# A change to a kernel

A Trainium2 kernel in Tile. Each change is traced through the code before it is run; then its result is given, and at the end why.

## The inputs

From the reference program:

~~~python
D_MODEL = 1024
BATCH = 1
SEQ = 256
DEPTH = 2
N_EVEN = (DEPTH + 1) // 2
N_ODD = DEPTH // 2
NSA_HEADS = 8
NSA_KV_HEADS = 2
NSA_GROUP = NSA_HEADS // NSA_KV_HEADS
NSA_HEAD_DIM = 64
CMP_BLOCK = 32
CMP_STRIDE = 16
SLC_BLOCK = 64
SLC_TOP_N = 16
SLC_LOCAL = 2
WINDOW = 512
Q_BLOCK = 128
FORCED_SCORE = 1e6
GDN_HEADS = 4
GDN_HEAD_DIM = 128
GDN_CONV = 4
GDN_CHUNK = 64
POOL_SIZES = (2, 4, 8, 16)
POOL_GROUP = D_MODEL // 4
D_FF = 2816
N_EXPERTS = 8
TOP_K = 2
D_FF_EXPERT = 3584
ROPE_THETA = 10000.0
LN_EPS = 1e-5
NORM_EPS = 1e-6
DN_ALPHA = (2 * DEPTH) ** 0.25
DN_BETA = (8 * DEPTH) ** -0.25
NSA_Q = NSA_HEADS * NSA_HEAD_DIM
NSA_KV = NSA_KV_HEADS * NSA_HEAD_DIM
NSA_GATES = 3 * NSA_HEADS
GDN_W = GDN_HEADS * GDN_HEAD_DIM
IN_SPLITS = (NSA_Q,) + (NSA_KV,) * 6 + (NSA_GATES,) + (GDN_W,) * 4 + (GDN_HEADS, GDN_HEADS)
D_IN = sum(IN_SPLITS)
D_MIX = NSA_Q + GDN_W
kernel_name = "hybrid_nsa_gdn_pool_moe"
F32 = jnp.float32
~~~

The reference program's inputs, by name, type and shape:

~~~text
x: float32 [1, 256, 1024]
ev_w_in: float32 [1, 1024, 3360]
ev_cmp_pe_k: float32 [1, 32, 64]
ev_cmp_w_k: float32 [1, 32, 64, 64]
ev_cmp_pe_v: float32 [1, 32, 64]
ev_cmp_w_v: float32 [1, 32, 64, 64]
ev_conv_w: float32 [1, 4, 1536]
ev_a_log: float32 [1, 4]
ev_dt_bias: float32 [1, 4]
ev_gdn_norm: float32 [1, 128]
ev_w_out: float32 [1, 1024, 1024]
ev_ln1_g: float32 [1, 1024]
ev_ln1_b: float32 [1, 1024]
ev_ffn_wg: float32 [1, 1024, 2816]
ev_ffn_wu: float32 [1, 1024, 2816]
ev_ffn_wd: float32 [1, 2816, 1024]
ev_ln2_g: float32 [1, 1024]
ev_ln2_b: float32 [1, 1024]
od_pool_w: float32 [1, 4, 256, 256]
od_pool_scale: float32 [1, 1024]
od_ln1_g: float32 [1, 1024]
od_ln1_b: float32 [1, 1024]
od_router_w: float32 [1, 1024, 8]
od_exp_wg: float32 [1, 8, 1024, 3584]
od_exp_wu: float32 [1, 8, 1024, 3584]
od_exp_wd: float32 [1, 8, 3584, 1024]
od_ln2_g: float32 [1, 1024]
od_ln2_b: float32 [1, 1024]
~~~

## The kernel

This version passes the check below. Parts that the changes do not touch are left out, as marked.

~~~python
import math
from contextlib import ExitStack, contextmanager
from types import SimpleNamespace
import numpy as np
import concourse.bass as bass
import concourse.tile as tile
from concourse import mybir
from concourse._compat import with_exitstack
F32 = mybir.dt.float32
F32R = mybir.dt.float32r
I32 = mybir.dt.int32
BF16 = mybir.dt.bfloat16
AF = mybir.ActivationFunctionType
OP = mybir.AluOpType
AX = mybir.AxisListType
PSUM = bass.MemoryType.PSUM
P = 128
S = 256
TT = S // P
D = 1024
KT = D // P
NH, NKV, HD = 8, 2, 64
NCMP, CSTRIDE = 15, 16
GH = 4
CH = 64
DFF = 2816
NE = 8
DFE = 3584
ALPHA = 4.0 ** 0.25
LN_EPS = 1e-5
NORM_EPS = 1e-6
RSQRT_SEED = 0x5F3759DF - (1 << 22) - (1 << 31)
BIG = 1e30
POOL_SIZES = (2, 4, 8, 16)
STG = 2048
HALF = STG // 2
FIRST = 600000
C = 96
ROUNDS = -(-S // C)
def _constants():
# ... lines 41 to 43 left out
    same = (col // CH) == (row // CH)
# ... lines 45 to 51 left out
    def table(pos):
        ang = (pos.astype(np.float32)[:, None] * inv[None, :]).astype(np.float32).astype(np.float64)
        c, s = np.cos(ang), np.sin(ang)
        return np.concatenate([c, c], 1), np.concatenate([-s, s], 1)
# ... lines 56 to 74 left out
    for b in (2, 4, 8, 16, 32):
        m = np.arange(HD) // b
        lv.append(((col // (2 * b)) == m[None, :]) & ((col // b) % 2 == 1))
    parts["lx"] = np.concatenate(lv, 1) * 1.0
    offs, mats, o = {}, [], 0
    for k, v in parts.items():
        offs[k] = (o, v.shape[1])
        o += v.shape[1]
        mats.append(np.broadcast_to(v, (P, v.shape[1])))
    consts = np.ascontiguousarray(np.concatenate(mats, 1).astype(np.float32))
    t = np.arange(S)
# ... lines 86 to 89 left out
        bands += [m[:P, :P], m[P:, P:], m[:P, P:P + 16]]
    bands = np.ascontiguousarray(np.concatenate(bands, 1).astype(np.float32))
    return consts, offs, bands
CONSTS, OFFS, BANDS = _constants()
@with_exitstack
def hybrid_kernel(ctx, tc, consts, bands, x, ev_w_in, ev_cmp_pe_k, ev_cmp_w_k, ev_cmp_pe_v, ev_cmp_w_v, ev_conv_w,
                  ev_a_log, ev_dt_bias, ev_gdn_norm, ev_w_out, ev_ln1_g, ev_ln1_b, ev_ffn_wg, ev_ffn_wu,
                  ev_ffn_wd, ev_ln2_g, ev_ln2_b, od_pool_w, od_pool_scale, od_ln1_g, od_ln1_b, od_router_w,
                  od_exp_wg, od_exp_wu, od_exp_wd, od_ln2_g, od_ln2_b, out):
    nc = tc.nc
    V, A, T, DMA = nc.vector, nc.scalar, nc.tensor, nc.sync
    persist = ctx.enter_context(tc.tile_pool(name="persist", bufs=1))
    wpool = ctx.enter_context(tc.tile_pool(name="wpool", bufs=4))
    stage_a = ctx.enter_context(tc.tile_pool(name="stage_a", bufs=4))
    ps_tp = ctx.enter_context(tc.tile_pool(name="ps_tp", bufs=2, space=PSUM))
    gone = [0]
    @contextmanager
    def urgent(offset):
        with tc.high_priority(offset - gone[0]):
            first = tc.cur_priority
            yield
            gone[0] += tc.cur_priority - first
    stages = [(stage_a, 4)]
    ring = []
    def stage_tile():
        if not ring:
            for pool, n in stages:
                ring.extend([pool] * n)
        return ring.pop(0).tile([P, STG], F32, name="stg", tag="stg")
    def halves(t, b):
        return r3(t[:, :HALF], b), r3(t[:, HALF:], b)
    def bank(name, pool=None):
        return (pool or ps_mm).tile([P, 512], F32, name=name, tag="bank")
    def r3(ap, b):
        return ap.rearrange("p (a b) -> p a b", b=b)
    def wchunk(loads, b, after=None):
        st = stage_tile()
        width = sum(n for _, n in loads)
        o = 0
        a = None
        for src, n in loads:
            assert src.shape[0] == P
            k = src.shape[1]
            assert n == src.shape[2]
            a = k
            DMA.dma_start(out=r3(st[:, :k * b], b)[:, :, o:o + n], in_=src)
            o += n
        assert o == b
        parts = []
        step = max(1, a // 2) if a * b > HALF else a
        for a0 in range(0, a, step):
            n = step * b
            wh = wpool.tile([P, HALF], F32R, name="wh", tag="wh")
            wl = wpool.tile([P, HALF], F32R, name="wl", tag="wl", bufs=4)
            src = st[:, a0 * b:a0 * b + n]
            with tc.high_priority(100000):
                split(wh[:, :n], wl[:, :n], src, after)
            h3, l3 = r3(wh[:, :n], b), r3(wl[:, :n], b)
            parts += [(h3[:, i], l3[:, i]) for i in range(step)]
        return parts
    def split(hi, lo, src, after=None):
        if after is None:
            A.copy(out=hi, in_=src)
        else:
            A.activation(hi, src, AF.Copy, scale=after)
        V.tensor_tensor(out=lo, in0=src, in1=hi.bitcast(F32), op=OP.subtract)
    def mm3(acc, lh, ll, rh, rl, first, last):
        T.matmul(acc, lhsT=ll, rhs=rh, start=first, stop=False)
        T.matmul(acc, lhsT=lh, rhs=rl, start=False, stop=False)
        T.matmul(acc, lhsT=lh, rhs=rh, start=False, stop=last)
    def krows(w):
        return w.rearrange("(k p) n -> p k n", p=P)
    def bcast_rows(v, n):
        return bass.AP(tensor=v.tensor, offset=v.offset, ap=[[0, P], [1, n]])
    def rsqrt(pool, v, scale, eps, shape, tag):
        t = pool.tile(shape, F32, name=tag + "t", tag=tag + "t")
        y = pool.tile(shape, F32, name=tag + "y", tag=tag + "y")
        z = pool.tile(shape, F32, name=tag + "z", tag=tag + "z")
        V.tensor_scalar(t, v, 0.5 * scale, 0.5 * eps, op0=OP.mult, op1=OP.add)
        V.tensor_scalar(y.bitcast(I32), t.bitcast(I32), -0.5, float(RSQRT_SEED), op0=OP.mult, op1=OP.add)
        for _ in range(3):
            if shape[1] == 1:
                V.scalar_tensor_tensor(z, y, y, t, op0=OP.mult, op1=OP.mult)
            else:
                V.tensor_tensor(out=z, in0=y, in1=y, op=OP.mult)
                V.tensor_tensor(out=z, in0=z, in1=t, op=OP.mult)
            V.scalar_tensor_tensor(y, z, -1.5, y, op0=OP.add, op1=OP.mult)
        return y
    def residual_norm(pool, t, accs, g, b, tmp, alpha=ALPHA, y=None, sums=None, mid=None, then=None):
        r = xt[:, t, :] if y is None else y
        sm_ = pool.tile([P, 2], F32, name="lnsm", tag="lnsm") if sums is None else sums
        if sums is None:
            for nb in range(2):
                xs_ = r[:, nb * 512:(nb + 1) * 512]
                V.scalar_tensor_tensor(xs_, xs_, alpha, accs[nb], op0=OP.mult, op1=OP.add, accum_out=sm_[:, nb:nb + 1])
        V.tensor_scalar(sm_[:, 0:1], sm_[:, 0:1], sm_[:, 1:2], -1.0 / D, op0=OP.add, op1=OP.mult)
        junk = pool.tile([P, D], BF16, name="lnjk", tag="lnjk", bufs=1)
        vs = pool.tile([P, 1], F32, name="lnvs", tag="lnvs")
        A.activation(junk, r, AF.Square, bias=sm_[:, 0:1], accum_out=vs)
        V.scalar_tensor_tensor(tmp, r, sm_[:, 0:1], g, op0=OP.add, op1=OP.mult)
        if mid is not None:
            mid()
        rstd = rsqrt(pool, vs, 1.0 / D, LN_EPS, [P, 1], "lnr")
        if then is not None:
            then(rstd)
        for nb in range(2):
            hs_ = slice(nb * 512, (nb + 1) * 512)
            V.scalar_tensor_tensor(r[:, hs_], tmp[:, hs_], rstd, b[:, hs_], op0=OP.mult, op1=OP.add)
        return rstd
    def load_pair(v1, v2, t=None):
        t = stage_tile() if t is None else t
        DMA.dma_start(out=t[:, :D], in_=bcast_rows(v1, D))
        DMA.dma_start(out=t[:, D:], in_=bcast_rows(v2, D))
        return t[:, :D], t[:, D:]
    def load_vec(pool, v, tag, n=D):
        t = pool.tile([P, n], F32, name=tag, tag=tag)
        DMA.dma_start(out=t, in_=bcast_rows(v, n))
        return t
    NCON, NKEEP = consts.shape[1], OFFS["rc"][0]
    keep = persist.tile([P, NKEEP], F32, name="keep")
    DMA.dma_start(out=keep[:, :P], in_=consts[:, :P])
    xt = persist.tile([P, TT, D], F32, name="xt")
# ... lines 212 to 214 left out
    def cst(name, rows=P):
        o, n = OFFS[name]
        return keep[:rows, o:o + n] if o < NKEEP else con[:rows, o - NKEEP:o - NKEEP + n]
    ident = cst("ident")
    def transpose_x(src, hi, lo, t, f32=None):
        for g in range(KT // 4):
            tp = bank("xtp", ps_tp)
            for j in range(4):
                k = 4 * g + j
                T.transpose(tp[:, j * P:(j + 1) * P], src[:, k * P:(k + 1) * P], ident)
            v = r3(tp, P)
            sl = (slice(None), slice(4 * g, 4 * g + 4), slice(t * P, (t + 1) * P))
            if f32 is not None:
                A.copy(out=f32[:, 4 * g:4 * g + 4, :], in_=v)
            else:
                split(hi[sl], lo[sl], v)
    front = ExitStack()
    fps = ExitStack()
    ps_mm = fps.enter_context(tc.tile_pool(name="ps_fm", bufs=3, space=PSUM))
    ps_g = fps.enter_context(tc.tile_pool(name="ps_g", bufs=3, space=PSUM))
    fp = front.enter_context(tc.tile_pool(name="front", bufs=1, side="right"))
    fw = front.enter_context(tc.tile_pool(name="fwork", bufs=2, side="right"))
    con = fp.tile([P, NCON - NKEEP], F32, name="con")
    xh = fp.tile([P, KT, S], F32R, name="xh")
    xl = fp.tile([P, KT, S], F32R, name="xl")
    w_in = krows(ev_w_in[0])
    for t in range(TT):
        transpose_x(xt[:, t, :], xh, xl, t)
    gatew = wchunk([(w_in[:, :, 1280:1304], 24), (w_in[:, :, 3352:3360], 8)], 32)
    cwr = fp.tile([48, P], F32, name="cwr")
    DMA.dma_start(out=cwr, in_=ev_conv_w[0].rearrange("j (b p) -> (j b) p", p=P))
    dtb = load_vec(fp, ev_dt_bias[0], "dtb", GH)
    alog = load_vec(fp, ev_a_log[0], "alog", GH)
    kw = [wchunk([(w_in[:, :, 1816:2072], 256)], 256)]
    DMA.dma_start(out=con, in_=consts[:, NKEEP:])
    kw.append(wchunk([(w_in[:, :, 2072:2328], 256)], 256))
    gnorm = load_vec(fp, ev_gdn_norm[0], "gnorm", P)
    DMA.dma_start(out=keep[:, P:], in_=consts[:, P:NKEEP])
    pek = fp.tile([16, 2, P], F32, name="pek")
    DMA.dma_start(out=pek[:, 0], in_=ev_cmp_pe_k[0].rearrange("(a b) d -> a (b d)", b=2))
    DMA.dma_start(out=pek[:, 1], in_=ev_cmp_pe_v[0].rearrange("(a b) d -> a (b d)", b=2))
    tp = bank("cwt", ps_tp)
    T.transpose(tp[:, :48], cwr, cst("ident", 48)[:, :48])
    cw = fp.tile([P, 48], F32, name="cw")
    A.copy(out=cw, in_=tp[:, :48])
    h4 = [P, GH, P]
    sm = [P, TT, GH]
    def col4(ap):
        return ap[:, :, None].to_broadcast(h4)
    def row4(ap):
        return ap[:, None, :].to_broadcast(h4)
    def gt(name, t):
        return fp.tile(h4, F32, name=f"{name}{t}", tag=f"{name}{t}")
    def conv_proj(kind, loaded=None):
        ys = fp.tile([P, GH, S], F32, name="ys%d" % kind)
        for c in range(2):
            c0 = 1304 + kind * 512 + c * 256
            wc = loaded[c] if loaded else wchunk([(w_in[:, :, c0:c0 + 256], 256)], 256)
            for b in range(2):
                h = 2 * c + b
                bi = kind * 4 + h
                acc = bank("accg")[:, :S]
                for k in range(KT):
                    mm3(acc, wc[k][0][:, b * P:(b + 1) * P], wc[k][1][:, b * P:(b + 1) * P], xh[:, k, :], xl[:, k, :],
                        k == 0, k == KT - 1)
                y = ys[:, h, :]
                with tc.high_priority(100):
                    A.activation(y, acc, AF.Copy, scale=cw[:, 36 + bi:37 + bi])
                    for j, s in ((2, 1), (1, 2), (0, 3)):
                        V.scalar_tensor_tensor(y[:, s:], acc[:, :S - s], cw[:, j * 12 + bi:j * 12 + bi + 1], y[:, s:],
                                               op0=OP.mult, op1=OP.add)
        A.activation(ys, ys, AF.Silu)
        return ys
    tok, gd = {(i, t): gt("tok%d" % i, t) for i in (1, 2) for t in range(TT)}, {0: {}, 1: {}}
    E = SimpleNamespace()
    ss = fp.tile([P, 2, TT, GH], F32, name="ss")
    def tokens(kind, ys):
        for t in range(TT):
            tp = r3(bank("gtp", ps_g), P)
            for h in range(GH):
                T.transpose(tp[:, h, :], ys[:, h, t * P:(t + 1) * P], ident)
            if kind == 2:
                V.tensor_tensor(out=tok[2, t], in0=tp, in1=col4(E.betar[:, t, :]), op=OP.mult)
                continue
            for h in range(GH):
                jk = fw.tile([P, P], BF16, name="jk", tag="jk", bufs=1)
                A.activation(jk, tp[:, h, :], AF.Square, accum_out=ss[:, kind, t, h:h + 1])
            if kind == 1:
                A.copy(out=tok[1, t], in_=tp)
    acc = bank("accs")[:32, :S]
    for k in range(KT):
        mm3(acc, *gatew[k], xh[:, k, :], xl[:, k, :], k == 0, k == KT - 1)
    smT = fp.tile([32, S], F32, name="smT")
    A.copy(out=smT, in_=acc)
    tp = bank("smt", ps_tp)
    for t in range(TT):
        T.transpose(tp[:, t * 32:(t + 1) * 32], smT[:, t * P:(t + 1) * P], cst("ident", 32)[:, :32])
    small = fp.tile([P, TT, 32], F32, name="small")
    A.copy(out=small, in_=r3(tp[:, :64], 32))
    sg = fp.tile([P, TT, 28], F32, name="sg")
    beta = sg[:, :, 24:28]
    gg = fp.tile(sm, F32, name="gg")
    with tc.high_priority(300):
# ... lines 318 to 320 left out
        nea = fp.tile([P, GH], F32, name="nea")
        A.activation(nea, alog, AF.Exp)
        ad = fp.tile(sm, F32, name="ad")
        V.tensor_tensor(out=ad, in0=small[:, :, 28:32], in1=dtb[:, None, :].to_broadcast(sm), op=OP.add)
        u1 = fp.tile(sm, F32, name="u1")
        V.scalar_tensor_tensor(u1, ad, -1.0, ad, op0=OP.mult, op1=OP.max)
        A.activation(u1, u1, AF.Exp, scale=-1.0)
        w1 = fp.tile(sm, F32, name="w1")
        V.tensor_scalar(w1, u1, 1.0, None, op0=OP.add)
        lnw = fp.tile(sm, F32, name="lnw")
        A.activation(lnw, w1, AF.Ln)
        V.tensor_scalar(w1, w1, -1.0, None, op0=OP.add)
        z0 = fp.tile(sm, F32, name="z0")
# ... lines 334 to 345 left out
        gcl = fp.tile([P, TT, 8], F32, name="gcl")
# ... lines 347 to 349 left out
    for t in range(TT):
        gr = r3(bank("gr", ps_g), P)
        for h in range(GH):
            T.matmul(gr[:, h, :], lhsT=gg[:, t, h:h + 1].to_broadcast([P, P]), rhs=cst("ucum"), start=True,
                     stop=True)
# ... lines 355 to 360 left out
        A.activation(d2, d2, AF.Exp)
        egr.append(e)
        dec.append(d1)
        dect.append(d2)
    ekd = fp.tile(sm, F32, name="ekd")
    V.tensor_tensor(out=ekd, in0=gcl[:, :, 4:8], in1=gc, op=OP.subtract)
    A.activation(ekd, ekd, AF.Exp)
    beg = fp.tile(sm, F32, name="beg")
    A.activation(beg, gc, AF.Exp)
    ysk = conv_proj(1, kw)
    with tc.high_priority(600):
        tokens(1, ysk)
        betar2 = fp.tile(sm, F32, name="betar2")
# ... lines 374 to 376 left out
        for t in range(TT):
            g = gd[t]
            kk = r3(bank("kk", ps_g), P)
            lm = dec[t]
            for h in range(GH):
                kh = ysk[:, h, t * P:(t + 1) * P]
                T.matmul(kk[:, h, :], lhsT=kh, rhs=kh, start=True, stop=True)
                V.scalar_tensor_tensor(lm[:, h, :], kk[:, h, :], betar2[:, t, h:h + 1], lm[:, h, :],
                                       op0=OP.mult, op1=OP.mult)
            tp = r3(bank("ltp", ps_g), P)
            for h in range(GH):
                T.transpose(tp[:, h, :], lm[:, h, :], ident)
            lt = gt("lt", t)
# ... lines 390 to 394 left out
        def transposed(t):
            tp = r3(bank("ttp", ps_tp), P)
            for h in range(GH):
                T.transpose(tp[:, h, :], gd[t]["Tm"][:, h, :], ident)
            A.copy(out=gd[t]["Tt"], in_=tp)
        for t in range(TT):
            transposed(t)
        for lvl in range(5):
            b = 2 << lvl
            for t in range(TT):
                g = gd[t]
                left = g["Tm"].rearrange("p h (n s b) -> p h n s b", s=2, b=b)[:, :, :, 0, :]
                xp = r3(bank("xp", ps_g)[:, :GH * HD], HD)
                for h in range(GH):
                    T.matmul(xp[:, h, :], lhsT=g["lt"][:, h, :], rhs=left[:, h], start=True, stop=True)
                xs = fw.tile([P, GH, HD], F32, name="xs", tag="xs")
                V.tensor_tensor(out=xs, in0=xp,
                                in1=cst("lx")[:, None, lvl * HD:(lvl + 1) * HD].to_broadcast([P, GH, HD]), op=OP.mult)
                yp = r3(bank("yp", ps_g)[:, :GH * HD], HD)
                for h in range(GH):
                    T.matmul(yp[:, h, :], lhsT=g["Tt"][:, h, :], rhs=xs[:, h, :], start=True, stop=True)
                V.tensor_tensor(out=left, in0=left, in1=yp.rearrange("p h (n b) -> p h n b", b=b), op=OP.subtract)
                transposed(t)
    def rope(src, nh, ctab, stab, rows, dst):
        t1 = fw.tile([P, 8, HD], F32, name="rp1", tag="rp1", bufs=1)
        t2 = fw.tile([P, 8, HD], F32, name="rp2", tag="rp2", bufs=1)
        t1, t2 = t1[:rows, :nh], t2[:rows, :nh]
        hf = HD // 2
        cb = ctab[:, None, :].to_broadcast([rows, nh, HD])
        sb = stab[:, None, :].to_broadcast([rows, nh, HD])
        V.tensor_tensor(out=t1, in0=src, in1=cb, op=OP.mult)
        V.tensor_tensor(out=t2[:, :, :hf], in0=src[:, :, hf:], in1=sb[:, :, :hf], op=OP.mult)
        V.tensor_tensor(out=t2[:, :, hf:], in0=src[:, :, :hf], in1=sb[:, :, hf:], op=OP.mult)
        for d in dst:
            V.tensor_tensor(out=d, in0=t1, in1=t2, op=OP.add)
    def tok_proj(c0, width, name="accn"):
        accs = [bank(name) for _ in range(TT)]
        if width == 512:
            parts = [(w_in[:, 4 * c:4 * c + 4, c0:c0 + 512], 4 * c) for c in range(2)]
        else:
            parts = [(w_in[:, :, c0:c0 + width], 0)]
        for src, k0 in parts:
            wc = wchunk([(src, width)], width)
            for t in range(TT):
                for k in range(len(wc)):
                    kk_ = k0 + k
                    mm3(accs[t][:, :width], xh[:, kk_, t * P:(t + 1) * P], xl[:, kk_, t * P:(t + 1) * P],
                        *wc[k], kk_ == 0, kk_ == KT - 1)
        return accs
    rc, rs = r3(cst("rc"), HD), r3(cst("rs"), HD)
    qT = fp.tile([P, 4, S], F32, name="nqT")
    KTt = fp.tile([P, NKV, 2, S], F32, name="nkT")
    Vt = fp.tile([P, TT, 2, NKV, HD], F32, name="nV")
    kraw = fp.tile([P, TT, 2, P], F32, name="kraw")
    def keys(br):
        for t in range(TT):
            kd2 = fw.tile([P, NKV, 2, HD], F32, name="kd2", tag="kd2")
            rope(r3(kraw[:, t, br], HD), NKV, rc[:, t, :], rs[:, t, :], P, [kd2[:, :, 0, :], kd2[:, :, 1, :]])
            tp = bank("ktp")
            for kv in range(NKV):
                T.transpose(tp[:, kv * P:(kv + 1) * P], kd2[:, kv].rearrange("p a b -> p (a b)"), ident)
            A.copy(out=KTt[:, :, br, t * P:(t + 1) * P], in_=r3(tp[:, :256], P))
    def delta_q():
        E.ysq = conv_proj(0)
        with tc.high_priority(900):
            tokens(0, E.ysq)
            rn = rsqrt(fp, ss, 1.0, NORM_EPS, [P, 2, TT, GH], "l2")
            E.betar = fp.tile(sm, F32, name="betar")
            V.tensor_tensor(out=E.betar, in0=rn[:, 1], in1=beta, op=OP.mult)
            E.rnq = fp.tile(sm, F32, name="rnq")
            V.tensor_scalar(E.rnq, rn[:, 0], float(P) ** -0.5, None, op0=OP.mult)
            V.tensor_tensor(out=beg, in0=beg, in1=betar2, op=OP.mult)
    def delta_v():
        E.ysv = conv_proj(2)
    def delta_rule():
        with tc.high_priority(0):
            tokens(2, E.ysv)
            for t in range(TT):
# ... lines 473 to 477 left out
                wb = r3(bank("wb", ps_g), P)
                for h in range(GH):
                    T.matmul(wb[:, h, :], lhsT=kbg[:, h, :], rhs=g["Tt"][:, h, :], start=True, stop=True)
                wT = gt("lt", t)
                A.copy(out=wT, in_=wb)
                ub = r3(bank("ub", ps_g), P)
                for h in range(GH):
                    T.matmul(ub[:, h, :], lhsT=g["Tt"][:, h, :], rhs=vb[:, h, :], start=True, stop=True)
                u = gt("dec", t)
# ... lines 487 to 489 left out
                ib = r3(bank("ib", ps_g), P)
                for h in range(GH):
                    T.matmul(ib[:, h, :], lhsT=ysk[:, h, ts_], rhs=E.ysq[:, h, ts_], start=True, stop=True)
                itr = dect[t]
# ... lines 494 to 499 left out
            for t in range(TT):
# ... lines 501 to 503 left out
                for c in range(P // CH):
                    r = slice(c * CH, (c + 1) * CH)
                    if state is None:
                        V.tensor_copy(vn[r], g["u"][r])
                    else:
                        sp = r3(bank("sp", ps_g), P)
                        for h in range(GH):
                            T.matmul(sp[r, h, :], lhsT=g["wT"][:, h, r], rhs=state[:, h, :], start=True, stop=True)
                        V.tensor_tensor(out=vn[r], in0=g["u"][r], in1=sp[r], op=OP.subtract)
                    if t < TT - 1 or c < P // CH - 1:
                        kv = r3(bank("kv", ps_g), P)
                        for h in range(GH):
                            T.matmul(kv[:, h, :], lhsT=g["kd"][r, h, :], rhs=vn[r, h, :], start=True, stop=True)
                        nst = fw.tile(h4, F32, name="state", tag="state")
                        if state is None:
                            A.copy(out=nst, in_=kv)
                        else:
                            last = c * CH + CH - 1
                            for h in range(GH):
                                V.scalar_tensor_tensor(nst[:, h, :], state[:, h, :], egr[t][:, h, last:last + 1],
                                                       kv[:, h, :], op0=OP.mult, op1=OP.add)
                    for h in range(GH):
                        if state is not None:
                            T.matmul(ob[r, h, :], lhsT=g["qg"][:, h, r], rhs=state[:, h, :], start=True, stop=False)
# ... lines 528 to 531 left out
                A.copy(out=o, in_=ob)
                E.og.append(o)
    def z_gate():
        E.zt = fp.tile([P, TT, 512], F32, name="zt")
        accs = tok_proj(2840, 512, "accz")
        for t in range(TT):
            A.activation(E.zt[:, t, :], accs[t], AF.Silu)
            zz = r3(E.zt[:, t, :], P)
            V.tensor_tensor(out=zz, in0=zz, in1=row4(gnorm), op=OP.mult)
    def sparse_qkv():
        accs = tok_proj(512, 512)
        E.cds = {}
        for t in range(TT):
            for i in range(2):
                E.cds[t, i] = fw.tile([P, NKV, 2, HD], F32, name="cd", tag="cd", bufs=4)
                A.copy(out=E.cds[t, i], in_=r3(accs[t][:, i * P:(i + 1) * P], HD)[:, :, None, :].to_broadcast([P, NKV, 2, HD]))
            A.copy(out=kraw[:, t, 0], in_=accs[t][:, 256:384])
            A.copy(out=Vt[:, t, 0].rearrange("p a b -> p (a b)"), in_=accs[t][:, 384:512])
        accs = tok_proj(1024, 256)
        for t in range(TT):
            A.copy(out=kraw[:, t, 1], in_=accs[t][:, :P])
            A.copy(out=Vt[:, t, 1].rearrange("p a b -> p (a b)"), in_=accs[t][:, P:256])
        accs = tok_proj(0, 512)
        for t in range(TT):
            qr = fw.tile([P, NH, HD], F32, name="qr", tag="qr")
            rope(r3(accs[t], HD), NH, rc[:, t, :], rs[:, t, :], P, [qr])
            tp = r3(bank("qtp"), P)
            for j in range(4):
                T.transpose(tp[:, j, :], qr[:, 2 * j:2 * j + 2, :].rearrange("p a b -> p (a b)"), ident)
            A.copy(out=qT[:, :, t * P:(t + 1) * P], in_=tp)
    def sparse_keys():
        keys(0)
        keys(1)
        E.KC = fp.tile([P, 32], F32, name="KC")
        E.VC = fp.tile([P, 4, HD], F32, name="VC")
        for i, wsrc in enumerate((ev_cmp_w_k, ev_cmp_w_v)):
# ... lines 568 to 576 left out
            pe = fw.tile([P, 16], F32, name="pe", tag="pe")
            A.copy(out=pe, in_=pt[:, :16])
            tb = fw.tile([P, 16, NKV, 16], F32, name="tb", tag="qr")
# ... lines 580 to 592 left out
            if i == 0:
                kcd = fw.tile([32, 2, HD], F32, name="kcd", tag="kcd", bufs=1)
# ... lines 595 to 598 left out
            else:
                v32 = fw.tile([32, HD], F32, name="v32", tag="v32", bufs=1)
# ... lines 601 to 606 left out
    def delta_out():
        with tc.high_priority(30):
            so = fp.tile(sm, F32, name="so")
            for t in range(TT):
                for h in range(GH):
                    jk = fw.tile([P, P], BF16, name="jk", tag="jk", bufs=1)
# ... lines 613 to 615 left out
            for t in range(TT):
                zz = r3(E.zt[:, t, :], P)
                tp = r3(bank("otp", ps_g), P)
                for h in range(GH):
                    V.scalar_tensor_tensor(E.og[t][:, h, :], E.og[t][:, h, :], rn[:, t, h:h + 1], zz[:, h, :],
                                           op0=OP.mult, op1=OP.mult)
                    T.transpose(tp[:, h, :], E.og[t][:, h, :], ident)
                split(oth[:, 4:8, t * P:(t + 1) * P], otl[:, 4:8, t * P:(t + 1) * P], tp)
    E.gates = sg[:, :, 0:24].rearrange("p t (h c) -> p t h c", c=3)
    oth, otl = xh, xl
    def compressed():
        E.PCT = fp.tile([P, 2, S], F32, name="PCT")
        cneg, cval = r3(cst("cneg"), 16), r3(cst("cval"), 16)
        c8 = [P, NH, 16]
        for t in range(TT):
# ... lines 631 to 636 left out
            s1 = fw.tile(c8, F32, name="cs1", tag="cs1")
            m1 = fw.tile([P, NH], F32, name="cm1", tag="cm1")
# ... lines 639 to 645 left out
            d1 = fw.tile([P, NH], F32, name="cd1", tag="cd1")
# ... lines 647 to 650 left out
            pc = fw.tile([P, NH, 32], F32, name="pc", tag="pc")
# ... lines 652 to 662 left out
    def attend(pair):
# ... lines 664 to 666 left out
        for t in range(TT):
# ... lines 668 to 671 left out
            for hh, sb in enumerate(sbs):
                dg = sb[:, :, t * P:nk]
                V.tensor_tensor(out=dg, in0=dg, in1=causal[:, None, :].to_broadcast([P, 2, P]), op=OP.add)
                mx = fw.tile([P, 2], F32, name="nmx", tag="nmx", bufs=4)
                V.tensor_reduce(out=mx, in_=sb, axis=AX.X, op=OP.max)
                V.tensor_scalar(mx, mx, -(HD ** -0.5), None, op0=OP.mult)
                pr = fw.tile([P, 2, S], F32, name="npr", tag="npr", bufs=4)
                sm_ = fw.tile([P, 2], F32, name="nsm", tag="nsm", bufs=4)
# ... lines 680 to 688 left out
        for hh in range(2):
            for br in range(2):
                tp = bank("npt", ps_tp)
                for t in range(TT):
                    for kb in range(t + 1):
                        o = t * P if kb == 0 else S
                        T.transpose(tp[:, o:o + P], prs[hh, t][:, br, kb * P:(kb + 1) * P], ident)
                pts[hh, br] = fw.tile([P, 3 * P], F32, name="npT", tag="npT", bufs=4)
# ... lines 697 to 700 left out
        for br in range(2):
            for hh, hp in enumerate(rows):
                T.matmul(ob[hp, :], lhsT=Vt[:, 0, br, kv, :], rhs=pts[hh, br][:, 0:S], start=False, stop=False)
            for hh, hp in enumerate(rows):
                T.matmul(ob[hp, P:S], lhsT=Vt[:, 1, br, kv, :], rhs=pts[hh, br][:, S:], start=False, stop=br == 1)
        split(oth[:, pair, :], otl[:, pair, :], ob)
    def ahead(section, offset):
        with tc.high_priority(offset):
            section()
    delta_q()
    ahead(sparse_qkv, 400)
    ahead(delta_v, 400)
    ahead(sparse_keys, 900)
    delta_rule()
    ahead(z_gate, 600)
    delta_out()
    ahead(compressed, 300)
    for pair in range(NH // 2):
        attend(pair)
    w_out = krows(ev_w_out[0])
    def out_half(c, nb, pool):
        wc = wchunk([(w_out[:, 4 * c:4 * c + 4, nb * 512:(nb + 1) * 512], 512)], 512)
        accs = []
        for t in range(TT):
            acc = bank("acco", pool)
            for k in range(4):
                kk_ = 4 * c + k
                mm3(acc, oth[:, kk_, t * P:(t + 1) * P], otl[:, kk_, t * P:(t + 1) * P], *wc[k], k == 0, k == 3)
            accs.append(acc)
        return accs
    for nb in range(2):
        for t, acc in enumerate(out_half(1, nb, (ps_g, ps_mm)[nb])):
            xs_ = xt[:, t, nb * 512:(nb + 1) * 512]
            V.scalar_tensor_tensor(xs_, xs_, ALPHA, acc, op0=OP.mult, op1=OP.add)
    g1, b1 = load_pair(ev_ln1_g[0], ev_ln1_b[0])
    wo = [wchunk([(w_out[:, 0:4, nb * 512:(nb + 1) * 512], 512)], 512) for nb in range(2)]
    accs = []
    for t in range(TT):
        for nb in range(2):
            acc = bank("acco", (ps_mm, ps_g)[t])
            for k in range(4):
                mm3(acc, oth[:, k, t * P:(t + 1) * P], otl[:, k, t * P:(t + 1) * P], *wo[nb][k], k == 0, k == 3)
            accs.append(acc)
    front.close()
    lnp = ctx.enter_context(tc.tile_pool(name="lnp", bufs=2))
    late = ctx.enter_context(tc.tile_pool(name="late", bufs=1))
    stage_b = ctx.enter_context(tc.tile_pool(name="stage_b", bufs=7))
    stages.append((stage_b, 7))
    NF = DFF // P
    ffn = ExitStack()
    mp = ctx.enter_context(tc.tile_pool(name="mp", bufs=1, side="right"))
    hid = [ffn.enter_context(tc.tile_pool(name="hid%d" % i, bufs=1, side="right")) for i in range(5)]
    def m_tile(i, name, dt=F32):
        return mp.tile([P, STG], dt, name=name, tag="m%d" % i)
    def h_tile(i, name, dt=F32):
        return hid[i].tile([P, STG], dt, name=name, tag="h")
    xh, xl = (r3(m_tile(i, "x1", F32R), S) for i in range(2))
    tmp = r3(h_tile(1, "tmp"), D)
    with tc.high_priority(FIRST):
        for t in range(TT):
            residual_norm(lnp, t, accs[2 * t:2 * t + 2], g1, b1, tmp[:, t], 1.0)
            transpose_x(xt[:, t, :], xh, xl, t)
    fps.close()
    ps_mm = ctx.enter_context(tc.tile_pool(name="ps_mm", bufs=6, space=PSUM))
    hh_, hl_ = [], []
    fg, fu, fd = krows(ev_ffn_wg[0]), krows(ev_ffn_wu[0]), krows(ev_ffn_wd[0])
    def swiglu_block(gacc, uacc, width, hi, lo, n=P):
        hs = late.tile([P, 512], F32, name="hs", tag="hs", bufs=2)
        hs = hs[:n, :width]
        A.activation(hs, gacc[:n, :width], AF.Silu)
        V.tensor_tensor(out=hs, in0=hs, in1=uacc[:n, :width], op=OP.mult)
        tp = bank("htp", ps_tp)
        for j in range(width // P):
            T.transpose(tp[:, j * n:(j + 1) * n], hs[:, j * P:(j + 1) * P], cst("ident", n)[:, :n])
        split(hi, lo, r3(tp[:, :width // P * n], n))
    for f0 in range(0, DFF, 512):
        width = min(512, DFF - f0)
        ac = {}
        for nm, wsrc in (("g", fg), ("u", fu)):
            for t in range(TT):
                ac[nm, t] = bank("acc" + nm)
            if width == 512:
                parts = [(wsrc[:, 4 * c:4 * c + 4, f0:f0 + 512], 4 * c) for c in range(2)]
            else:
                parts = [(wsrc[:, :, f0:f0 + width], 0)]
            if f0 == 0 and nm == "g":
                parts = [(sum((wchunk([(src, width)], width) for src, _ in parts), []), 0)]
            for src, k0 in parts:
                wc = src if f0 == 0 and nm == "g" else wchunk([(src, width)], width)
                for t in range(TT):
                    for k in range(len(wc)):
                        kk_ = k0 + k
                        mm3(ac[nm, t][:, :width], xh[:, kk_, t * P:(t + 1) * P], xl[:, kk_, t * P:(t + 1) * P],
                            *wc[k], kk_ == 0, kk_ == KT - 1)
        hbh, hbl = halves(m_tile(2, "hhl", F32R) if f0 == 2048 else h_tile((1, 2, 3, 4, 0, 0)[f0 // 512], "hhl", F32R), S)
        for t in range(TT):
            sl = (slice(None), slice(0, width // P), slice(t * P, (t + 1) * P))
# ... lines 798 to 800 left out
    def pool_weights():
        st = stage_tile()
        DMA.dma_start(out=r3(st, 256), in_=od_pool_w[0].rearrange("g (c p) d -> p (g c) d", p=P))
        sc = stage_tile()[:, :D]
        DMA.dma_start(out=sc, in_=bcast_rows(od_pool_scale[0], D))
        v = st.rearrange("p (g c d) -> p g c d", c=2, d=256)
        s4 = sc.rearrange("p (g d) -> p g d", d=256)[:, :, None, :].to_broadcast([P, 4, 2, 256])
        V.tensor_tensor(out=v, in0=v, in1=s4, op=OP.mult)
        split(xh, xl, r3(st, 256))
        return [(xh[:, i], xl[:, i]) for i in range(8)]
    accs = {(t, nb): bank("accd") for t in range(TT) for nb in range(2)}
    def down(t, f, w):
        for nb in range(2):
            hs_ = slice(nb * 512, (nb + 1) * 512)
            mm3(accs[t, nb], hh_[f][:, t * P:(t + 1) * P], hl_[f][:, t * P:(t + 1) * P], w[0][:, hs_], w[1][:, hs_],
                done[t] == 0, done[t] == NF - 1)
        done[t] += 1
    done = [0, 0]
    order = list(range(16, NF)) + list(range(16))
    for f in order[:-4:2]:
        wc = wchunk([(fd[:, f:f + 2, :], D)], D)
        for t in range(TT):
            for i in range(2):
                down(t, f + i, wc[i])
    wc = sum((wchunk([(fd[:, f:f + 2, :], D)], D) for f in order[-4::2]), [])
    for t in range(TT):
        for f, w in zip(order[-4:], wc):
# ... lines 828 to 833 left out
    def pool_mean(t):
        yh, yl = (r3(wpool.tile([P, HALF], F32R, name="y", tag=n), P) for n in ("wh", "wl"))
# ... lines 836 to 847 left out
    def pool_mix(yh, yl):
        accs = []
        for nb in range(2):
            acc = bank("accp")
            for g in range(2):
                for c in range(2):
                    k = 4 * nb + 2 * g + c
                    mm3(acc[:, g * 256:(g + 1) * 256], yh[:, k], yl[:, k],
                        *pwc[k], c == 0, c == 1)
            accs.append(acc)
        return accs
    rw = late.tile([P, KT, NE], F32, name="rw")
    DMA.dma_start(out=rw, in_=krows(od_router_w[0]))
    b8 = late.tile([P, TT * C], F32, name="b8", tag="oh")[:KT, :P]
    DMA.dma_start(out=b8, in_=od_ln1_b[0].rearrange("(k p) -> k p", p=P))
    tp = bank("b8t", ps_tp)
    T.transpose(tp[:, :KT], b8, cst("ident", KT)[:, :KT])
    bcol = late.tile([P, KT], F32, name="bcol")
    A.copy(out=bcol, in_=tp[:, :KT])
    tp = bank("brw", ps_tp)
    for k in range(KT):
        T.matmul(tp[:, :NE], lhsT=bcol[:, k:k + 1].to_broadcast([P, P]), rhs=rw[:, k, :], start=k == 0, stop=k == KT - 1)
    brw = late.tile([P, NE], F32, name="brw")
    A.copy(out=brw, in_=tp[:, :NE])
    cbf = late.tile([P, 2, P], BF16, name="cbf")
# ... lines 873 to 875 left out
    pcol = late.tile([P, 1], F32, name="pcol")
    number = late.tile([P, TT], BF16, name="number")
    junk = lnp.tile([P, D], BF16, name="lnjk", tag="lnjk", bufs=1)[:, :P]
# ... lines 879 to 881 left out
    means, mixed = [], []
    tmp = r3(h_tile(1, "tmp"), D)
    for t in range(TT):
        with urgent(FIRST):
            residual_norm(lnp, t, [accs[t, nb] for nb in range(2)], g2, b2, tmp[:, t])
            means.append(pool_mean(t))
    for t in range(TT):
        with urgent(FIRST):
            mixed.append(pool_mix(*means[t]))
    e3 = [P, TT, NE]
    lgs = late.tile(e3, F32, name="lgs")
    route = late.tile([P, 3, TT, NE], F32, name="route")
    rank, sel, gate = route[:, 0], route[:, 1], route[:, 2]
    selb = late.tile(e3, BF16, name="selb")
    tri = r3(cst("tri"), NE)
    for t in range(TT):
        with urgent(FIRST):
            lg = bank("lg")
            x2T = r3(wpool.tile([P, HALF], F32, name="x2T", tag="wh"), P)
            tmp = wpool.tile([P, D], F32, name="tmp3", tag="wl")
            def logits():
                transpose_x(tmp, None, None, t, f32=x2T)
                for k in range(KT):
                    T.matmul(lg[:, :NE], lhsT=x2T[:, k, :], rhs=rw[:, k, :], start=k == 0, stop=k == KT - 1)
            def choose(rstd):
                V.scalar_tensor_tensor(lgs[:, t, :], lg[:, :NE], rstd, brw, op0=OP.mult, op1=OP.add)
                li = lgs[:, t, None, :].to_broadcast([P, NE, NE])
                lj = lgs[:, t, :, None].to_broadcast([P, NE, NE])
                eq = late.tile([P, NE, NE], F32, name="eq", tag="eq", bufs=2)
                V.tensor_tensor(out=eq, in0=li, in1=lj, op=OP.is_equal)
                V.tensor_tensor(out=eq, in0=eq, in1=tri, op=OP.mult)
                gr_ = late.tile([P, NE, NE], F32, name="gr_", tag="gr_", bufs=2)
# ... lines 914 to 917 left out
                V.tensor_scalar(sel[:, t], sel[:, t], 1.5, None, op0=OP.is_lt)
            residual_norm(lnp, t, mixed[t], g3, b3, tmp, mid=logits, then=choose)
    with urgent(FIRST):
        rk = bank("rk")
# ... lines 922 to 927 left out
        after = late.tile([P, 1], F32, name="after")
        V.tensor_scalar(after, sel[:, 1, 0:1], 0.0, 1.0, op0=OP.mult, op1=OP.add)
    ffn.close()
    stage_c = [ctx.enter_context(tc.tile_pool(name="stage_c%d" % i, bufs=1, side="right")) for i in range(5)]
    stages += [(stage_c[i], 1) for i in (3, 4, 0, 1, 2)]
    rowbuf = r3(m_tile(0, "rowbuf"), D)
    ehl = m_tile(1, "ehl", F32R)
    eh, el = (r3(ehl[:, o:o + KT * C], C) for o in (0, KT * C))
    hbc = m_tile(2, "hbc", F32R)
    hbd = late.tile([P, 2, 4 * C], F32R, name="hbd")
    pairs = [(r3(h, C), r3(l, C)) for h, l in ((hbc[:, 0:4 * C], hbc[:, 4 * C:8 * C]), (hbc[:, 8 * C:12 * C], hbc[:, 12 * C:16 * C]),
                                               (hbc[:, 16 * C:20 * C], ehl[:, 2 * KT * C:2 * KT * C + 4 * C]), (hbd[:, 0], hbd[:, 1]))]
    turn = [0]
    def hpair():
        turn[0] = (turn[0] + 1) % 4
        return pairs[turn[0]]
    def bc(ap):
        return ap[:, :, None].to_broadcast(e3)
# ... lines 946 to 949 left out
    def slots(e, dt=F32):
        oh = late.tile([P, TT * C], F32, name="oh", tag="oh")
        oh = r3(oh if dt is F32 else oh[:, :C].bitcast(dt), C)
        for t in range(TT):
            V.tensor_scalar(oh[:, t, :], iota[:, :C], rank[:, t, e:e + 1], sel[:, t, e:e + 1], op0=OP.is_equal, op1=OP.mult)
        return oh
    def places(oh):
        tp = bank("ohT", ps_tp)
        for t in range(TT):
            T.transpose(tp[:C, t * P:(t + 1) * P], oh[:, t, :], ident)
        ot = late.tile([P, S], F32R, name="ot", tag="ot")[:C]
        A.copy(out=ot, in_=tp[:C, :S])
        return ot
    def gather(e):
        oh = slots(e)
        for half in range(2):
            gb = r3(bank("gb", ps_tp)[:, :4 * C], C)
            for j in range(4):
                k = 4 * half + j
                for t in range(TT):
                    T.matmul(gb[:, j, :], lhsT=xt[:, t, k * P:(k + 1) * P], rhs=oh[:, t, :],
                             start=t == 0, stop=t == TT - 1)
            split(eh[:, 4 * half:4 * half + 4, :], el[:, 4 * half:4 * half + 4, :], gb)
        return oh
    def fetch(e):
        ohb = slots(e, BF16)
        ix = bank("ix", ps_tp)[:C, 0:1]
        for t in range(TT):
            T.matmul(ix, lhsT=ohb[:, t, :], rhs=number[:, t:t + 1], start=t == 0, stop=t == TT - 1)
        idx = late.tile([P, 1], I32, name="idx", tag="idx")[:C]
        V.tensor_copy(idx, ix)
        nc.gpsimd.indirect_dma_start(out=rowbuf[:C, 0], out_offset=None, in_=xd,
                                     in_offset=bass.IndirectOffsetOnAxis(ap=idx, axis=0))
    def turned():
        for half in range(2):
            gb = bank("gb", ps_tp)
            for j in range(4):
                k = 4 * half + j
                T.transpose(gb[:, j * C:(j + 1) * C], rowbuf[:C, 0, k * P:(k + 1) * P], cst("ident", C)[:, :C])
            split(eh[:, 4 * half:4 * half + 4, :], el[:, 4 * half:4 * half + 4, :], r3(gb[:, :4 * C], C))
    BLOCKS = [(f0, min(1024, DFE - f0)) for f0 in range(0, DFE, 1024)]
    def expert(wg, wu, wd, ahead=None, after=None, during=None):
        dacc = []
        def up_block(b):
# ... lines 994 to 996 left out
            for nm, wsrc in (("g", wg), ("u", wu)):
                ac[nm] = [bank("acc" + nm)[:C] for _ in range(width // 512)]
                first = (after,) if after is not None and nm == "g" and b == 0 else ()
                for c in range(KT // nk):
                    wc = wchunk([(wsrc[:, nk * c:nk * c + nk, f0:f0 + width], width)], width, *first)
                    for k in range(nk):
                        kk_ = nk * c + k
                        for i, acc in enumerate(ac[nm]):
                            hs_ = slice(i * 512, (i + 1) * 512)
                            mm3(acc, eh[:, kk_, :], el[:, kk_, :], wc[k][0][:, hs_], wc[k][1][:, hs_],
                                kk_ == 0, kk_ == KT - 1)
            made = []
            for ga, ua in zip(ac["g"], ac["u"]):
                made.append(hpair())
                swiglu_block(ga, ua, 512, *made[-1], C)
            return made
        def down_block(b, made):
# ... lines 1014 to 1016 left out
            f0, width = BLOCKS[b][0] // P, BLOCKS[b][1] // P
            loads = [wd[:, f0 + f:f0 + f + 2, :] for f in range(0, width, 2)]
            wcs = [wchunk([(src, D)], D) for src in loads] if last else None
            for nbs in ([0], [1]) if last else ([0, 1],):
                for c, src in enumerate(loads):
                    wc = wcs[c] if last else wchunk([(src, D)], D)
                    for k in range(2):
                        hb, hc = made[(2 * c + k) // 4]
                        f = (2 * c + k) % 4
                        for nb in nbs:
                            hs_ = slice(nb * 512, (nb + 1) * 512)
                            mm3(dacc[nb], hb[:, f, :], hc[:, f, :], wc[k][0][:, hs_], wc[k][1][:, hs_],
                                b == 0 and c == 0 and k == 0, last and c == len(loads) - 1 and k == 1)
        prev = up_block(0)
        if during is not None:
# ... lines 1032 to 1042 left out
    def store(e, dacc):
        for nb in range(2):
            A.copy(out=rowbuf[:C, 1, nb * 512:(nb + 1) * 512], in_=dacc[nb])
        nc.gpsimd.dma_start(out=yd[1 + e * C:1 + (e + 1) * C, :], in_=rowbuf[:C, 1])
    def scatter(dacc, ot, gcol):
        for nb in range(2):
            yh_, yl_ = (hbc[:C, (2 * nb + i) * 512:(2 * nb + i + 1) * 512] for i in range(2))
            split(yh_, yl_, dacc[nb])
            for t in range(TT):
                sb = bank("scat", ps_tp)
                T.matmul(sb, lhsT=ot[:, t * P:(t + 1) * P], rhs=yl_, start=True, stop=False)
                T.matmul(sb, lhsT=ot[:, t * P:(t + 1) * P], rhs=yh_, start=False, stop=True)
                xs_ = yt[:, t, nb * 512:(nb + 1) * 512]
                V.scalar_tensor_tensor(xs_, sb, gcol[:, t:t + 1], xs_, op0=OP.mult, op1=OP.add,
                                       accum_out=sums[:, t, nb:nb + 1])
    eg, eu, ed = od_exp_wg[0], od_exp_wu[0], od_exp_wd[0]
    sums = late.tile([P, TT, 2], F32, name="sums")
# ... lines 1060 to 1063 left out
    nmax = late.tile([P, 1], I32, name="nmax")
    V.tensor_reduce(out=nmax, in_=rk[:, 16:24], axis=AX.X, op=OP.max)
    pick = late.tile([P, 2, TT, NE], F32, name="pick")
    twoi = late.tile([P, 2, TT], I32, name="twoi")
    gates = late.tile([P, 2, TT], F32, name="gates")
    def picks(made):
        m0 = late.tile([P, TT], F32, name="m0")
        late1 = late.tile([P, 2], F32, name="late1")
        V.tensor_scalar(late1[:, 0:1], el[:, KT - 1, 0:1].bitcast(F32), 0.0, 1.0, op0=OP.mult, op1=OP.add)
        V.tensor_scalar(late1[:, 1:2], late1[:, 0:1], float(C), None, op0=OP.mult)
        V.tensor_scalar(gate, lgs, late1[:, 0:1], None, op0=OP.mult)
# ... lines 1075 to 1084 left out
        two = late.tile([P, 2, TT], F32, name="two")
# ... lines 1086 to 1099 left out
    def collect():
        kept["yt"] = r3(m_tile(0, "yt"), D)
        stages.remove((stage_c[2], 1))
        ring[:] = [pool for pool in ring if pool is not stage_c[2]]
        kept["rows"] = r3(stage_c[2].tile([P, STG], F32, name="rows", tag="stg"), D)
        for i, rows in enumerate((kept["yt"], kept["rows"])):
            for t in range(TT):
                nc.gpsimd.indirect_dma_start(out=rows[:, t, :], out_offset=None, in_=yd,
                                             in_offset=bass.IndirectOffsetOnAxis(ap=twoi[:, i, t:t + 1], axis=0))
    def add_up(made):
        one = late.tile([P, 1], F32, name="one")
        V.tensor_scalar(one, made[0][0][:, 0, 0:1].bitcast(F32), 1.0, 1.0, op0=OP.max, op1=OP.min)
        V.tensor_scalar(gates, gates, one, None, op0=OP.mult)
        yb, rows = kept["yt"], kept["rows"]
        for t in range(TT):
            V.tensor_scalar(yb[:, t, :], yb[:, t, :], gates[:, 0, t:t + 1], None, op0=OP.mult)
            V.scalar_tensor_tensor(yb[:, t, :], rows[:, t, :], gates[:, 1, t:t + 1], yb[:, t, :], op0=OP.mult, op1=OP.add)
        for t in range(TT):
            V.scalar_tensor_tensor(yb[:, t, :], xt[:, t, :], ALPHA, yb[:, t, :], op0=OP.mult, op1=OP.add)
    for e in range(NE):
        end = e == NE - 1
        if end:
            collect()
        dacc = expert(krows(eg[e]), krows(eu[e]), krows(ed[e]), None if end else e + 1, after if e == 0 else None,
                      {0: picks, NE - 1: add_up}.get(e))
        if not end:
# ... lines 1126 to 1130 left out
    g4, b4 = load_pair(od_ln2_g[0], od_ln2_b[0], stage_c[0].tile([P, STG], F32, name="g4b4", tag="stg"))
    tmp4 = r3(stage_c[1].tile([P, STG], F32, name="tmp4", tag="stg"), D)
    most = nc.values_load(nmax[0:1, 0:1], min_val=0, max_val=S)
    with tc.If(most > C):
        ring.clear()
        stages[:] = [(stage_a, 4)]
        with tc.For_i(0, ROUNDS - 1, 1):
            V.tensor_scalar(rank, rank, -float(C), None, op0=OP.add)
            with tc.For_i(0, NE, 1) as i:
                def sub(w):
                    return w[bass.ds(i, 1)].rearrange("o (k p) n -> p (o k) n", p=P)
                ot = places(gather(0))
                scatter(expert(sub(eg), sub(eu), sub(ed)), ot, gate[:, :, 0])
                sh = late.tile([P, 3, TT, NE], F32, name="sh", tag="sh")
# ... lines 1145 to 1148 left out
    for t in range(TT):
        residual_norm(lnp, t, None, g4, b4, tmp4[:, t], y=yt[:, t, :], sums=sums[:, t, :])
        for nb in range(2):
            hs_ = slice(nb * 512, (nb + 1) * 512)
            DMA.dma_start(out=ov[:, t, hs_], in_=yt[:, t, hs_])
_INS = ['x', 'ev_w_in', 'ev_cmp_pe_k', 'ev_cmp_w_k', 'ev_cmp_pe_v', 'ev_cmp_w_v', 'ev_conv_w', 'ev_a_log',
# ... lines 1155 to 1157 left out
_OUTS = [((1, 256, 1024), 'float32')]
def kernel(**inputs):
# ... lines 1160 to 1166 left out
    for name, a in (("consts", CONSTS), ("bands", BANDS)):
        arrays[f"in_{name}_dram"] = a
        args.append(nc.dram_tensor(f"in_{name}_dram", a.shape, _mybir.dt.from_np(a.dtype), kind="ExternalInput").ap())
    for name in _INS:
        a = _np.ascontiguousarray(inputs[name])
        arrays[f"in_{name}_dram"] = a
        args.append(nc.dram_tensor(f"in_{name}_dram", a.shape, _mybir.dt.from_np(a.dtype), kind="ExternalInput").ap())
    for i, (shape, dtype) in enumerate(_OUTS):
        dt = _mybir.dt.from_np(_np.dtype(dtype))
        args.append(nc.dram_tensor(f"out_{i}_dram", shape, dt, kind="ExternalOutput").ap())
# ... lines 1177 to 1182 left out
~~~

## The check

Each version is built for the chip and then run in the instruction-level simulator with its race detector on. The run must end, and the outputs must be finite and agree with the reference within bounds. A version can fail by a data race, a semaphore race, a deadlock, NaN or inf, wrong values, a read of memory that it has not written, or a refusal by the build. The simulator fills memory that was never written with NaN and refuses most reads of bytes that still belong to an earlier tile. Tile gives a tile its slot at its first write; tiles of one tag take their slots in the order in which the code first writes them, while other ready work may be reordered; a deadlock over slots is found when the kernel is built.

## Change 1, to the kernel above

~~~diff
--- before.py
+++ after.py
@@ -122,7 +122,7 @@
         return (pool or ps_mm).tile([P, 512], F32, name=name, tag="bank")
     def r3(ap, b):
         return ap.rearrange("p (a b) -> p a b", b=b)
-    def wchunk(loads, b, after=None):
+    def wchunk(loads, b, after=None, homes=None):
         st = stage_tile()
         width = sum(n for _, n in loads)
         o = 0
@@ -139,8 +139,11 @@
         step = max(1, a // 2) if a * b > HALF else a
         for a0 in range(0, a, step):
             n = step * b
-            wh = wpool.tile([P, HALF], F32R, name="wh", tag="wh")
-            wl = wpool.tile([P, HALF], F32R, name="wl", tag="wl", bufs=4)
+            if homes:
+                wh, wl = homes.pop(0)
+            else:
+                wh = wpool.tile([P, HALF], F32R, name="wh", tag="wh")
+                wl = wpool.tile([P, HALF], F32R, name="wl", tag="wl", bufs=4)
             src = st[:, a0 * b:a0 * b + n]
             with tc.high_priority(100000):
                 split(wh[:, :n], wl[:, :n], src, after)
@@ -733,7 +736,11 @@
             xs_ = xt[:, t, nb * 512:(nb + 1) * 512]
             V.scalar_tensor_tensor(xs_, xs_, ALPHA, acc, op0=OP.mult, op1=OP.add)
     g1, b1 = load_pair(ev_ln1_g[0], ev_ln1_b[0])
-    wo = [wchunk([(w_out[:, 0:4, nb * 512:(nb + 1) * 512], 512)], 512) for nb in range(2)]
+    woh, wol = (fp.tile([P, KT, S], F32R, name="wo" + n, tag=n).rearrange("p a b -> p (a b)") for n in ("xh", "xl"))
+    ysr = [fp.tile([P, GH, S], F32R, name="woy%d" % i, tag="ys%d" % i).rearrange("p a b -> p (a b)") for i in range(3)]
+    homes = [(woh[:, :HALF], wol[:, :HALF]), (woh[:, HALF:], wol[:, HALF:]), (ysr[0], ysr[1]),
+             (ysr[2], wpool.tile([P, HALF], F32R, name="wl", tag="wl", bufs=4))]
+    wo = [wchunk([(w_out[:, 0:4, nb * 512:(nb + 1) * 512], 512)], 512, homes=homes) for nb in range(2)]
     accs = []
     for t in range(TT):
         for nb in range(2):
~~~

### Trace

**Step 1. The diff, hunk by hunk.**
- Hunk 1: `wchunk` gains a parameter `homes=None`. No buffer is touched.
- Hunk 2: inside the split loop, `wh, wl = homes.pop(0)` replaces the two `wpool.tile` calls when `homes` is non-empty. It touches tags "wh" and "wl" of `wpool`.
- Hunk 3: before the last projection half, five new tiles are requested from pool `fp` (bufs=1): names "woxh" and "woxl" with tags "xh" and "xl", and "woy0" to "woy2" with tags "ys0" to "ys2". One `wl` tile comes from `wpool`. They form a list `homes` of four pairs, and `wo` is built with it.

**Step 2. Hunk 1, other callers.** Every other call passes `loads, b` and at most `after` (`expert` uses `*first`). So `homes` is None there, `if homes:` is false, and the old allocation runs. Closed by the default in the signature.

**Step 3. Hunk 2, the count of pops.** Each `wo` call loads `w_out[:, 0:4, ...]` with n = 512, so a = 4 and b = 512. a*b = 2048 > HALF = 1024, hence `step` = 2 and the loop runs a0 = 0 and 2, each with n = 1024.
- nb = 0, a0 = 0: pops `(woh[:, :HALF], wol[:, :HALF])`.
- nb = 0, a0 = 2: pops `(woh[:, HALF:], wol[:, HALF:])`.
- nb = 1, a0 = 0: pops `(ysr[0], ysr[1])`.
- nb = 1, a0 = 2: pops `(ysr[2], wl)`.

Four pops meet four entries, so the list neither runs dry nor leaves one behind. Widths: "woxh" is [P, 8, 256], flattened to 2048 columns, and each half is 1024. Each "woy" is [P, 4, 256], flattened to 1024. All equal n.

**Step 4. Are the operands legal?** `A.copy(out=hi, in_=src)` writes F32R into SBUF, and `V.tensor_tensor` reads `src` and `hi.bitcast(F32)` and writes `lo`. That is two SBUF inputs, both starting at partition 0, so they share a start quadrant. The matmul operands remain F32R slices of 512 columns or 128 columns. Nothing in type or shape changes from the `wpool` version.

**Step 5. Do the tags really name the old slots?** The old tiles are `xh = fp.tile([P, KT, S], F32R, name="xh")`, the same for `xl`, and `ys = fp.tile([P, GH, S], F32, name="ys%d" % kind)`, none with an explicit tag. For xh and xl, variable name and name agree, so the tag is "xh" or "xl" under either reading of the default. For `ys`, `delta_rule` reads `ysk` and `E.ysq` in one matmul. With a pool of bufs=1 and one common tag "ys" they could not both live, so the tag there must be the name: ys0, ys1, ys2. All five new tiles therefore contend for one slot each, with a predecessor of equal byte size (8192 for xh and xl, 4096 for ys).

**Step 6. The ys slots: are their old tiles finished?** `ysq` is tag ys0, `ysk` ys1, `ysv` ys2. The printed readers are `tokens`, the `kk` matmul and the `ib` matmul in `delta_rule`. None follows the `wo` lines, and none depends on `wo`. Lines 494 to 499 and 501 to 503 are left out and belong to `delta_rule`, which is called earlier. On the printed lines these slots come free, and Tile orders the new first write behind the release.

**Step 7. The xh and xl slots: who still reads the old tiles?** The line `oth, otl = xh, xl` makes the attention outputs live in the very same tile objects. Writers: `split(oth[:, 4:8, ...], otl[:, 4:8, ...], tp)` in `delta_out` and `split(oth[:, pair, :], otl[:, pair, :], ob)` in `attend` for pair 0 to 3. Readers: `out_half(1, nb, ...)` takes k index 4 to 7, before the new tiles. Then the last loop, after the new tiles, holds

`mm3(acc, oth[:, k, t * P:(t + 1) * P], otl[:, k, t * P:(t + 1) * P], *wo[nb][k], k == 0, k == 3)`

with k 0 to 3 for both t and both nb. Its stationary operand is the old xh/xl tile. The question is whether the old tiles can be released before the new ones are first written.

**Step 8. Running the first trip.** t = 0, nb = 0, k = 0. The matmuls read `oth[:, 0, 0:128]` and `otl[:, 0, 0:128]` from the old tiles, and `wo[0][0]`, which is columns 0 to 511 of `woh` and of `wol`. So:
- this matmul needs the `split` that writes `woh[:, :HALF]` and `wol[:, :HALF]`;
- that split is the first write of "woxh" and "woxl", and needs the only slot of tags "xh" and "xl";
- the slot comes free when the old `xh` and `xl` are released, which follows all accessors of those tiles;
- the accessors include this same matmul.

That is a closed cycle. The middle trip (t = 0, nb = 1, k = 2) reads `wo[1][2]` from `ysr[2]` and the `wl` tile, yet also reads `oth[:, 2, ...]`, so it too holds the release. The last trip (t = 1, nb = 1, k = 3) does likewise.

**Step 9. Could anything break the cycle?** A second buffer would, but `fp` is opened with `bufs=1` and the tag calls carry no `bufs`. Could `oth` have been rebound before the loop? The only rebinding printed, `xh, xl = (r3(m_tile(...)...` in the feed-forward set-up, comes later and alters xh and xl, not `oth`. Could priority help? `tc.high_priority(100000)` moves a ready instruction earlier and does not free a slot. Could the new write simply overwrite the old bytes, yielding wrong values instead? The release is generated per tile and depends on all accessors, so the scheduler holds the write rather than allowing it.

**Step 10. The remaining place: the extra `wl` tile.** It is one of four `wl` buffers, first written by the fourth split. Earlier `wl` tiles are read by the `out_half` matmuls, which do not depend on `wo`. No fault there beyond what step 8 already blocks.

**Step 11. Weighing.** The ys homes, counts and shapes hold up. The homes on tags "xh" and "xl" take the slot of tiles that the consuming matmuls still read as `oth` and `otl`. The wait is circular on every schedule, and slot scheduling comes before any simulated value, so the expected first failure is a deadlock found when the kernel is built.

Verdict before the run: it deadlocks (chance of passing: 3 in 100).

### Result

The version deadlocked.

~~~text
DeadlockException: Deadlock detected!
Tile woxh_2152 (needed by I-2160, InstTensorCopy from kernel.py::155) is waiting for a slot of tag 'xh' of pool 'front' (bufs=1); all of that tag's slots are held by xh_85.
Tile stg_2435 (needed by I-2436, InstDMACopy from kernel.py::135) is waiting for a slot of tag 'stg' (without tag= or offset=, a tile's tag is its name) of pool 'stage_a' (bufs=4); all of that tag's slots are held by stg_2149, stg_2158, stg_2341, stg_2401.
Tile wl_2348 (needed by I-2350, InstTensorTensor from kernel.py::158) is waiting for a slot of tag 'wl' (without tag= or offset=, a tile's tag is its name) of pool 'wpool' (bufs=4); all of that tag's slots are held by wl_2157, wl_2334, wl_2338, wl_2344.
Tile wh_2403 (needed by I-2405, InstTensorCopy from kernel.py::155) is waiting for a slot of tag 'wh' (without tag= or offset=, a tile's tag is its name) of pool 'wpool' (bufs=4); all of that tag's slots are held by wh_2333, wh_2337, wh_2343, wh_2347.
If the tiles on a line above must be live at the same time, raise bufs= for their tag or give some of them another tag.
  line 1184, in kernel: with _tile.TileContext(nc, schedule_with_timeline_sim=True) as tc:
~~~

## Trying a fix

Step 8 found this cycle: woxh_2152, wanted by the copy I-2160, waits for tag 'xh' of 'front' (bufs=1), held by xh_85, alias `oth`. The stg, wl_2348 and wh_2403 lines are likely queued consequences. The repair tried here supplies other finished homes: zt, nqT, nkT, plus one `wh`.

~~~diff
--- before.py
+++ after.py
@@ -737,8 +737,9 @@
             V.scalar_tensor_tensor(xs_, xs_, ALPHA, acc, op0=OP.mult, op1=OP.add)
     g1, b1 = load_pair(ev_ln1_g[0], ev_ln1_b[0])
-    woh, wol = (fp.tile([P, KT, S], F32R, name="wo" + n, tag=n).rearrange("p a b -> p (a b)") for n in ("xh", "xl"))
-    ysr = [fp.tile([P, GH, S], F32R, name="woy%d" % i, tag="ys%d" % i).rearrange("p a b -> p (a b)") for i in range(3)]
-    homes = [(woh[:, :HALF], wol[:, :HALF]), (woh[:, HALF:], wol[:, HALF:]), (ysr[0], ysr[1]),
-             (ysr[2], wpool.tile([P, HALF], F32R, name="wl", tag="wl", bufs=4))]
+    ysr = [fp.tile([P, GH, S], F32R, name="wo" + n, tag=n).rearrange("p a b -> p (a b)")
+           for n in ("ys0", "ys1", "ys2", "zt", "nqT", "nkT")]
+    homes = [(ysr[0], ysr[1]), (ysr[2], ysr[3]), (ysr[4], ysr[5]),
+             (wpool.tile([P, HALF], F32R, name="wh", tag="wh"),
+              wpool.tile([P, HALF], F32R, name="wl", tag="wl", bufs=4))]
     wo = [wchunk([(w_out[:, 0:4, nb * 512:(nb + 1) * 512], 512)], 512, homes=homes) for nb in range(2)]
     accs = []
~~~

The last projection reads xh and xl only as `oth` and `otl`, so their slots are no longer requested. The tiles zt, nqT and nkT each hold 1024 four-byte elements per partition, exactly one half chunk, and their printed uses end with `delta_out` and `attend`, which never wait for `wo`. Four pops still meet four pairs and no slot grows. The remaining risk is a left-out reader or tile of those tags, or a second slot cycle hidden by the first. Chance of passing: 88 in 100.

The patched version passed the check.

The run confirms that `homes` on `ys0` to `ys2`, `zt`, `nqT` and `nkT`, plus one `wpool` pair, builds and passes; the patched version was not run on a chip. The patch cures the fault. It gives up one of seven `front` homes. The forecast's "their printed uses end with `delta_out` and `attend`" holds for `zt` only: printed lines only write `nqT` and `nkT`, so `attend` as reader was a guess at left-out lines.

## Why change 1 failed

A bufs=1 tag passes to a new tile only after all accessors of the old one. A matmul that reads the old tile and needs the new tile's contents therefore closes a cycle. The message names the waiting tile `woxh_2152` and the holder `xh_85`; `oth, otl = xh, xl` shows which later matmuls still read the holder.

In the passing kernel all four pairs came from `wpool`, so tags `xh` and `xl` were never asked for twice in `front`.

On a chip. The build stops while the instructions are being ordered, so no program exists and nothing reaches a chip.

The trace in hindsight. The forecast was right. Step 8 decided it, on the `oth` readers set out in step 7.

Step 6 is false in "The printed readers are `tokens`, the `kk` matmul and the `ib` matmul": `conv_proj` also reads the tile, in `A.activation(ys, ys, AF.Silu)` and in the taps on `y[:, s:]`. These too precede `wo`, so its finding stands. It rested partly on left-out lines of `delta_rule`.

The message settles step 5: without `tag=` or `offset=`, a tile's tag is its name. It names no `ys` tag as waiting, and the patched version reuses `ys0`, `ys1` and `ys2` and passes, which supports step 6 for all three.

To carry over. When a change gives new tiles a tag whose slots are all taken by existing tiles (here one slot, bufs=1), follow every alias of the old tile whose slot is needed (here `oth`, `otl`) and check that no access to it, read or write, depends on the new tile, directly or through other instructions.
